# A change to a kernel

A Trainium2 kernel in raw Bass. Each change is traced through the code before it is run; then its result is given, and at the end why.

## The inputs

From the reference program:

~~~python
D_MODEL = 2048
BATCH = 1
SEQ = 256
DEPTH = 2
CHUNK = 64
N_MIXERS = 2
N_A = (DEPTH + 1) // 2
N_B = DEPTH // 2
RMS_EPS = 1e-6
A_HEAD = 64
A_HEADS = D_MODEL // A_HEAD
A_DECAY_LORA = max(32, int(round(1.8 * D_MODEL ** 0.5 / 32)) * 32)
A_AAA_LORA = max(32, int(round(1.8 * D_MODEL ** 0.5 / 32)) * 32)
A_MV_LORA = max(32, int(round(1.3 * D_MODEL ** 0.5 / 32)) * 32)
A_GATE_LORA = max(32, int(round(0.6 * D_MODEL ** 0.8 / 32)) * 32)
A_GN_EPS = A_HEAD * 1e-5
B_HEADS = 16
B_HEAD_DIM = 128
B_KV_RANK = 512
B_IDX_HEADS = 8
B_IDX_DIM = 128
TOPK_MAX = 256
Q_BLOCK = 128
B_Q_W = B_HEADS * B_HEAD_DIM
B_QI_W = B_IDX_HEADS * B_IDX_DIM
B_IN_W = B_Q_W + B_KV_RANK + B_QI_W + B_IDX_DIM + B_IDX_HEADS
B_SCALE = B_HEAD_DIM ** -0.5
B_IDX_W_SCALE = (B_IDX_HEADS ** -0.5) * (B_IDX_DIM ** -0.5)
D_FF = ((8 * D_MODEL // 3 + 255) // 256) * 256
kernel_name = 'hybrid_rwkv7_dsa_adaln_encoder'
~~~

The reference program's inputs, by name, type and shape:

~~~text
x: float32 [1, 256, 2048]
c: float32 [1, 2048]
ada_w: float32 [2, 2048, 12288]
ada_b: float32 [2, 12288]
a_mu: float32 [1, 6, 2048]
a_w_rkv: float32 [1, 3, 2048, 2048]
a_w0: float32 [1, 2048]
a_w1: float32 [1, 2048, 96]
a_w2: float32 [1, 96, 2048]
a_a0: float32 [1, 2048]
a_a1: float32 [1, 2048, 96]
a_a2: float32 [1, 96, 2048]
a_v0: float32 [0, 2048]
a_v1: float32 [0, 2048, 64]
a_v2: float32 [0, 64, 2048]
a_g1: float32 [1, 2048, 256]
a_g2: float32 [1, 256, 2048]
a_k_k: float32 [1, 2048]
a_k_a: float32 [1, 2048]
a_r_k: float32 [1, 32, 64]
a_ln_w: float32 [1, 2048]
a_ln_b: float32 [1, 2048]
a_w_o: float32 [1, 2048, 2048]
b_w_in: float32 [1, 2048, 3720]
b_kv_norm: float32 [1, 512]
b_kidx_norm: float32 [1, 128]
b_w_uk: float32 [1, 16, 128, 512]
b_w_uv: float32 [1, 16, 512, 128]
b_w_o: float32 [1, 2048, 2048]
f_w1: float32 [2, 2048, 5632]
f_w3: float32 [2, 2048, 5632]
f_w2: float32 [2, 5632, 2048]
final_norm: float32 [2048]
~~~

## The kernel

This version passes the check below. Parts that the changes do not touch are left out, as marked.

~~~python
from contextlib import ExitStack
import concourse.bass as bass
from concourse import mybir
P = 128
T = 256
D = 2048
KT = D // P
FF = 5632
FT = FF // P
HD = 64
C = 64
NC = T // C
COLS = 256
UK = 4
UNIT = UK * COLS
RAW, SPL = 8, 4
# ... lines 17 to 33 left out
MUL, ADD, SUB, MAX = ALU.mult, ALU.add, ALU.subtract, ALU.max
# ... lines 35 to 41 left out
ARMED = frozenset(LINEAR_ARMED + HEADS_ARMED)
def one(name):
    return 1 if name in ARMED else 0
# ... lines 45 to 51 stand in the diff
        self.small = prog.small
    def dve_start(self, dve):
        pass
    def dve_end(self, dve):
        pass
    def act(self, act, i, g, used):
        self.small_out(act, i, g, used)
    def small_out(self, act, i, g, used):
        p = self.p
        act.wait_ge(p.s("unit_used"), i * 8 + used)
        act.wait_ge(p.s(f"group_taken{g}"), i + (self.c0 + 1))
        p.nc.scalar.activation(self.small[:, g], p.ps[:, 2 * g:2 * g + 2, T:2 * T], ACT.Copy).then_inc(p.s(f"small_out{g}"), 1)
    def halves_added(self, dve, i, g, out):
        p = self.p
        dve.wait_ge(p.s(f"small_out{g}"), i + (self.c0 + 1))
        p.nc.vector.tensor_tensor(out, p.ps[:, 2 * g:2 * g + 2, 0:T], self.small[:, g], ADD).then_inc(p.s(f"group_taken{g}"), 1)
class Normed:
    def __init__(self, prog, shift, scale):
        self.p, self.shift, self.scale = prog, shift, scale
        self.n0, self.t0, self.a0 = prog.norms, prog.normed, KT * prog.acts
        self.x0 = prog.gateds
        prog.norms += 1
        prog.normed += KT
        prog.acts += 1
# ... lines 76 to 80 left out
        for piece in (self.shift, self.scale):
# ... lines 82 to 84 left out
    def first(self, dve, k):
# ... lines 86 to 88 left out
        at = 16 * self.scale + k
# ... lines 90 to 94 left out
        at = 16 * self.shift + k
# ... lines 96 to 99 left out
        at = 16 * self.shift + k
        p.nc.vector.scalar_tensor_tensor(p.act_lo[:, k, :], p.nt[:, k % 4, :], p.mod[:, at:at + 1],
                                         p.act_hi[:, k, :].bitcast(F32), ADD, SUB).then_inc(p.s("act_ready"), 1)
class Mixed:
    def __init__(self, prog, mu, dst):
        self.p, self.mu, self.hi, self.lo = prog, mu, dst[:, :, 0, :], dst[:, :, 1, :]
        self.m0, self.a0 = prog.mixes, KT * prog.acts
        prog.mixes += KT
        prog.acts += 1
# ... lines 109 to 129 left out
    def first(self, dve, k):
# ... lines 131 to 143 left out
    def pe_wait(self, pe, tiles):
        pe.wait_ge(self.p.s("act_ready"), self.a0 + tiles)
    def beside_act(self, act, i, g):
        for b in range(2):
            self.m1(act, i * 4 + (2 * g + b), b)
        for b in range(2):
            self.copy(act, i * 4 + (2 * g + b), 2 * g + b)
    def beside_dve(self, dve, i, g):
        for b in range(2):
            k = i * 4 + (2 * g + b)
            dve.wait_ge(self.p.s("act_ready"), k + (self.a0 - 3))
            self.mix(dve, k, b, self.p.mixf[:, 2 * g + b:2 * g + b + 1, :])
        for b in range(2):
            self.low(dve, i * 4 + (2 * g + b), 2 * g + b)
class MixedWhole:
    def __init__(self, prog, inputs):
        self.p, self.inputs, self.m0 = prog, inputs, prog.mixes
        prog.mixes += KT * len(inputs)
# ... lines 162 to 177 left out
    def beside_act(self, act, i, g):
        for mu, tiles, k, step, c in self.steps(i, g):
            self.act_one(act, mu, k, step, c)
    def beside_dve(self, dve, i, g):
        for mu, tiles, k, step, c in self.steps(i, g):
            self.dve_one(dve, mu, tiles, k, step, c)
class ToScratch(Evac):
    has_pool = True
    def __init__(self, prog, quantity, n):
        super().__init__(prog)
        self.q, self.n = quantity, n
    def dve(self, dve, i, g, used):
        p = self.p
        if not (isinstance(i, int) and i + self.c0 == 0):
            dve.wait_ge(p.s(f"stored{g}"), i * 16 + 16 * self.c0)
        self.halves_added(dve, i, g, p.stg[g][:])
    def pool(self, pool):
        p = self.p
        with pool.Fori(0, self.n) as i:
            for g in range(2):
                pool.wait_ge(p.s(f"group_taken{g}"), i + (self.c0 + 2))
                pool.dma_start(p.scr[self.q, bass.ds(i * 4 + 2 * g, 2)].rearrange("m p t -> p m t"),
                               p.stg[g][:]).then_inc(p.s(f"stored{g}"), 16)
class AddGated(Evac):
# ... lines 202 to 216 stand in the diff
        if not self.squares:
# ... lines 218 to 225 stand in the diff
        self.halves_added(dve, i, g, p.gsum[:, g])
        dve.wait_ge(p.s(f"group_taken{g}"), i + (self.c0 + 2))
        for b in range(2):
            m = i * 4 + (2 * g + b)
            last = p.nc.vector.scalar_tensor_tensor(p.x[:, bass.ds(m, 1), :], p.gsum[:, g, b:b + 1, :],
                                                    p.mod[:, bass.ds(m + 16 * self.gate, 1)], p.x[:, bass.ds(m, 1), :], MUL, ADD)
# ... lines 232 to 240 stand in the diff
        self.c = prog.glus
        prog.glus += n
    def act(self, act, i, g, used):
        p, nc, s = self.p, self.p.nc, self.p.s
        self.small_out(act, i, g, used)
        if g == 0:
            act.wait_ge(s("group_taken0"), i + (self.c0 + 2))
            act.wait_ge(s("hidden"), i + (self.c + 1))
            nc.scalar.activation(p.sig[:], p.sgt[:], ACT.Sigmoid).then_inc(s("sigmoid"), 1)
        else:
            act.wait_ge(s("hidden"), i + (self.c + 2))
            nc.scalar.activation(p.hid_hi[:, bass.ds(i * 2, 2), :], p.hf[:], ACT.Copy).then_inc(s("hid_hi"), 1)
    def dve(self, dve, i, g, used):
# ... lines 254 to 257 left out
        else:
            dve.wait_ge(s("sigmoid"), i + (self.c + 1))
            nc.vector.tensor_tensor(p.sgt[:], p.sgt[:], p.sig[:], MUL).then_inc(s("silu"), 1)
            dve.wait_ge(s("hid_lo"), i + (self.c + 1))
            self.halves_added(dve, i, 1, p.hf[:])
            dve.wait_ge(s("silu"), i + (self.c + 1))
            dve.wait_ge(s("group_taken1"), i + (self.c0 + 2))
            nc.vector.tensor_tensor(p.hf[:], p.sgt[:], p.hf[:], MUL).then_inc(s("hidden"), 1)
            dve.wait_ge(s("hidden"), i + (self.c + 2))
            dve.wait_ge(s("hid_hi"), i + (self.c + 1))
            nc.vector.tensor_tensor(p.hid_lo[:, bass.ds(i * 2, 2), :], p.hf[:], p.hid_hi[:, bass.ds(i * 2, 2), :].bitcast(F32),
                                    SUB).then_inc(s("hid_lo"), 1)
    def pe_wait(self, pe, tiles):
        pe.wait_ge(self.p.s("hid_lo"), self.c + 1 + (tiles + 1) // 2)
class ToProj(Evac):
    def __init__(self, prog):
        super().__init__(prog)
        self.small = prog.small_beside_proj
    def dve(self, dve, i, g, used):
        p = self.p
        self.halves_added(dve, i, g, p.proj[:, bass.ds(i * 4 + 2 * g, 2), :])
    def dve_end(self, dve):
        p = self.p
        for g in range(2):
            dve.wait_ge(p.s(f"group_taken{g}"), p.cgs_of_proj)
# ... lines 283 to 293 stand in the diff
        self.s0, self.p0, self.c0 = p.split_units, p.pairs, p.cgs
        p.split_units += 8 * n
        p.pairs += n
        p.cgs += n
        self.split_before, p.split_ahead = p.split_ahead, bool(following and "size" in following)
        self.ahead = following["size"] if p.split_ahead else None
        self.stretches, self.sums, at = [], {}, 0
        if p.rows_done is not None:
            self.sums[0], p.rows_done = p.take_piece(p.rows_done), None
        for lo, hi, a in ada:
# ... lines 304 to 315 left out
    def over(self, eng, lo, hi, body):
        if hi - lo == 1:
            body(lo)
# ... lines 319 to 324 stand in the diff
            p.load_unit(sp, u, self.phase["source"](0, u))
        def raw_pair(i, source, a, r):
            for u in range(RAW):
                if source is not None:
                    sp.wait_ge(s("unit_split"), i * 8 + (self.s0 + u + 1))
# ... lines 330 to 332 left out
        for lo, hi, a in self.stretches:
            self.over(sp, lo, min(hi, n - 1), lambda i: raw_pair(i, lambda i, u: self.phase["source"](i + 1, u), a, i - lo))
        lo, hi, a = self.stretches[-1]
        raw_pair(n - 1, (lambda i, u: self.following["source"](0, u)) if self.following else None, a, n - 1 - lo)
    def scalar(self, act):
        p, s0, p0, size, n = self.p, self.s0, self.p0, self.size, self.n
        prepare, evac = self.prepare, self.evac
        for u in range(4):
# ... lines 341 to 348 stand in the diff
                for k in range(4 * u, 4 * u + 2):
                    prepare.high(act, k)
        if prepare:
# ... lines 352 to 357 stand in the diff
                p.split_hi(act, i, u, s0, p0, size)
            if piece is not None:
                p.ada_row_out(act, *piece)
# ... lines 361 to 363 left out
        def body(i, piece=None):
            half(i, piece)
            for u in range(4):
                p.split_hi(act, i + 1, u, s0, p0, size)
# ... lines 368 to 378 stand in the diff
        self.over(act, at, n - 1, body)
        half(n - 1, self.sums.get(n - 1))
# ... lines 381 to 387 stand in the diff
        p, s0, size, n = self.p, self.s0, self.size, self.n
# ... lines 389 to 396 stand in the diff
                else:
                    for k in range(4 * u - 2, 4 * u):
                        prepare.low(dve, k)
                for k in range(4 * u, 4 * u + 4):
                    prepare.first(dve, k)
                    if k >= 4 * u + 2:
                        prepare.low(dve, k - 2)
        if prepare:
# ... lines 405 to 410 stand in the diff
                for u in range(4, 7):
                    p.split_lo(dve, i, u, s0, size)
                if piece is not None:
# ... lines 414 to 424 left out
                for u in range(4):
                    if a is not None and u == 3:
                        p.ada_add(dve, a, i - lo, 1)
                    if not tail:
# ... lines 429 to 439 stand in the diff
            if hi == n and first < n:
                body(n - 1, True)
        evac.dve_end(dve)
    def tensor(self, pe):
        p, s, n, kt = self.p, self.p.s, self.n, self.kt
# ... lines 445 to 451 stand in the diff
                    u = 4 * g + q
                    if u == 5 and piece is not None:
                        p.ada_turn(pe, *piece)
# ... lines 455 to 478 stand in the diff
    has_pool = True
    inner = ((0, (0, 1), 8, 96, (4,), 1), (2, (2, 3, 4, 5), 4, 256, (6, 7), 2), (1, (6, 7), 8, 96, (5,), 3))
    groups = [(q, n + t) for n in range(0, 8, 2) for q in range(2) for t in range(2)] + [(2, n) for n in range(8)]
    first = 4
    def __init__(self, prog, following):
        self.p, self.following = prog, following
        self.p0, self.n0, self.units, self.c0 = prog.pairs, prog.natives, prog.split_units, prog.cgs
        self.m0 = prog.mixes - 2 * KT
        prog.pairs += 2
        prog.natives += 16
        self.mixed = MixedWhole(prog, [(4, prog.lmix[1])])
        I = prog.i
        self.w2, self.a2, self.g2 = I["a_w2"][0], I["a_a2"][0], I["a_g2"][0].rearrange("(k p) n -> p k n", p=P)
        self.taken_first, self.groups_taken = len(self.groups) - 8, 3 + len(self.groups)
# ... lines 493 to 503 left out
    def sync(self, sp):
        p, s = self.p, self.p.s
        for u in range(RAW):
            sp.wait_ge(s("native_used"), self.n0 + u + 1)
# ... lines 508 to 530 left out
        p, nc, s, ps = self.p, self.p.nc, self.p.s, self.p.ps
# ... lines 532 to 561 left out
        p, nc, s, ps = self.p, self.p.nc, self.p.s, self.p.ps
# ... lines 563 to 580 left out
    def tensor(self, pe):
        p, nc, s, ps = self.p, self.p.nc, self.p.s, self.p.ps
        for n, units, kt, cols, banks, done in self.inner:
            for u in units:
                pe.wait_ge(s(f"unit_loaded{u}"), 16 * (self.p0 + 1))
                w = p.raw[:, u, 0:kt * cols].rearrange("p (k n) -> p k n", k=kt)
                k0 = (u - units[0]) * kt
# ... lines 588 to 603 left out
class Prologue:
    has_pool = True
    slots = 6
    rows_bank, sums_bank = (7, 5, 7, 5), 4
    units = [(q, piece, kk) for q in range(4) for kk in range(4) for piece in range(2)]
    last = 2
# ... lines 610 to 613 left out
    def __init__(self, prog, mixed, first):
# ... lines 615 to 617 left out
        I = prog.i
# ... lines 619 to 646 left out
    def pe_wait(self, pe, tiles):
        self.mixed.pe_wait(pe, tiles)
    def sync(self, sp):
        p, s, I = self.p, self.p.s, self.p.i
# ... lines 651 to 655 left out
        for n, (q, piece, kk) in enumerate(self.units):
# ... lines 657 to 721 left out
    def scalar(self, act):
        p, nc, s, ps = self.p, self.p.nc, self.p.s, self.p.ps
        act.wait_ge(s("c_loaded"), 16)
        nc.scalar.activation(p.tmp[:, 0, 0:KT], p.sc[:], ACT.Sigmoid).then_inc(s("first_scalar"), 1)
# ... lines 726 to 733 left out
        for k in range(KT):
            if k >= 2:
                self.after_square(act, k - 2)
            nc.scalar.activation(p.tmp[:, k % 2, :], p.x[:, k, :], ACT.Square).then_inc(s("first_scalar"), 1)
        p.rstd_from_sums(act, 0)
        for q in range(3):
# ... lines 740 to 746 stand in the diff
            nc.scalar.activation(p.hpad[:, k, 1:T + 1], p.hpad[:, k, 1:T + 1], ACT.Identity, scale=p.mod[:, 16 + k:17 + k],
                                 bias=p.mod[:, k:k + 1]).then_inc(s("first_scalar"), 1)
# ... lines 749 to 757 left out
    def vector(self, dve):
        p, nc, s, ps = self.p, self.p.nc, self.p.s, self.p.ps
        self.after_scalar(dve, "sigmoid", 1)
        nc.vector.tensor_tensor(p.sc[:], p.sc[:], p.tmp[:, 0, 0:KT], MUL).then_inc(s("first_vector"), 1)
        self.after_turn(dve, 0)
        for n, (t, r, at) in enumerate(self.tables):
# ... lines 764 to 771 left out
        for piece in range(1, 12, 3):
            at = slice(PV_ADA + 16 * piece, PV_ADA + 16 * piece + 16)
            nc.vector.tensor_scalar(p.pv[:, at], p.pv[:, at], 1.0, None, ADD).then_inc(s("first_vector"), 1)
# ... lines 775 to 792 left out
        q, piece, kk = self.units[n]
# ... lines 794 to 808 left out
        for piece in range(2):
# ... lines 810 to 827 left out
        q, piece, kk = self.units[n]
# ... lines 829 to 838 left out
    def row_out(self, act, q):
        p = self.p
        self.after_part(act, 8 * q + 7)
        if q:
            act.wait_ge(p.s("ada_summed"), q)
        p.nc.scalar.activation(p.stg[1][0:1].rearrange("p a t -> p (a t)"), p.ps[0:1, self.rows_bank[q], :], ACT.Copy).then_inc(p.s("row_out"), 1)
    def sums(self, pe, q):
# ... lines 846 to 857 left out
    def squares(self, pe, ks):
# ... lines 859 to 863 left out
    def tensor(self, pe):
        p, nc, s, ps = self.p, self.p.nc, self.p.s, self.p.ps
        pe.wait_ge(s("made"), self.ident_made)
        pe.wait_ge(s("rows_loaded"), 16 * len(self.rows))
        for n, (t, r, at) in enumerate(self.tables):
# ... lines 869 to 882 left out
        for n in range(1, len(self.units) - self.last, 2):
            self.part(pe, n)
            if n % 8 == 1 and n > 1:
                self.sums(pe, n // 8 - 1)
            if n in (1, 3):
                self.squares(pe, range(8) if n == 1 else range(8, KT))
# ... lines 889 to 901 stand in the diff
class IndexKey:
    has_pool = True
    def __init__(self, prog, following):
        self.p, self.following = prog, following
        self.s0, self.p0 = prog.split_units, prog.pairs
        prog.split_units += 8
        prog.pairs += 1
        self.n = 2 * 136
        self.rows, prog.rows_done = prog.take_piece(prog.rows_done), None
    def sync(self, sp):
        p = self.p
        sp.wait_ge(p.s("cleared"), 1)
        for u in range(RAW):
            sp.wait_ge(p.s("unit_split"), self.s0 + u + 1)
            p.load_unit(sp, u, self.following["source"](0, u))
    def scalar(self, act):
        p = self.p
        act.wait_ge(p.s("cleared"), 1)
        for u in range(RAW):
            p.split_hi(act, 0, u, self.s0, self.p0, self.n)
        act.wait_ge(p.s("unit_used"), self.s0 + 8)
        p.nc.scalar.activation(p.small_beside_proj[:, 0], p.ps[:, 4:6, T:2 * T], ACT.Copy).then_inc(p.s("key_small"), 1)
        p.ada_row_out(act, *self.rows)
    def vector(self, dve):
        p = self.p
        dve.wait_ge(p.s("cleared"), 1)
# ... lines 928 to 941 left out
        pool.sem_inc(self.p.s("cleared"), 1)
class Attention:
    has_pool = False
# ... lines 945 to 947 left out
    def __init__(self, prog):
        self.p = prog
        self.n = HEADS // 2
        self.units = prog.split_units
        self.rows = 160
        prog.rows_done = 10
# ... lines 954 to 957 left out
    def pe_wait(self, pe, tiles):
        pe.wait_ge(self.p.s("o_lo"), tiles + 1)
# ... lines 960 to 970 left out
    def scalar(self, act):
        p, nc, s, ps, A = self.p, self.p.nc, self.p.s, self.p.ps, self.p.A
        nc.scalar.preload_act_table_set("natural_log_exp_and_others")
        for c in (4, 0, 1, 2, 3):
# ... lines 975 to 981 left out
            src = p.proj[:, 16 + c, :] if c < 4 else p.kiw[:, 0, :]
# ... lines 983 to 988 left out
        for kt in range(2):
# ... lines 990 to 1012 left out
        def body(i, more):
# ... lines 1014 to 1042 left out
    def vector(self, dve):
        p, nc, s, ps, A = self.p, self.p.nc, self.p.s, self.p.ps, self.p.A
# ... lines 1045 to 1069 left out
        for n in range(TOPK // 8):
            for qt in range(2):
                src = (p.wrk if n else p.sco)[:, qt, 0:width[qt]]
# ... lines 1073 to 1075 left out
            for qt in range(2):
                src = (p.wrk if n else p.sco)[:, qt, 0:width[qt]]
# ... lines 1078 to 1111 left out
    def tensor(self, pe):
        p, nc, s, ps, A = self.p, self.p.nc, self.p.s, self.p.ps, self.p.A
# ... lines 1114 to 1122 left out
        for kt in range(2):
# ... lines 1124 to 1156 left out
        def body(i, more):
# ... lines 1158 to 1192 left out
class Final:
    has_pool = False
    def __init__(self, prog):
        self.p, self.n0, self.x0 = prog, prog.norms, prog.gateds
# ... lines 1197 to 1237 left out
class Stage:
    has_pool = False
    def __init__(self, sync, scalar, vector, tensor):
        self.sync, self.scalar, self.vector, self.tensor = sync, scalar, vector, tensor
class Program:
    def __init__(self, nc, ctx, ins, out):
# ... lines 1244 to 1247 left out
        self.pairs = 0
        self.cgs = 0
        self.natives = 0
# ... lines 1251 to 1258 stand in the diff
        self.spills = 0
        self.acts = 0
        self.ada_zeros = 0
# ... lines 1262 to 1267 left out
    def s(self, name):
        if name not in self.sems:
            self.sems[name] = self.nc.alloc_semaphore(name)
        return self.sems[name]
# ... lines 1272 to 1275 left out
    def arm(self, eng, names):
        for name in names:
            eng.sem_inc(self.s(name), 1)
    def layout(self):
        nc = self.nc
        at = [16512]
        def place(name, shape, dt=F32, offset=None):
            size = 4
# ... lines 1284 to 1291 left out
        self.whi, o_split = place("whi", [P, SPL, UNIT], F32R)
        self.wlo, _ = place("wlo", [P, SPL, UNIT], F32R)
# ... lines 1294 to 1302 left out
        self.hid_hi, self.hid_lo = self.hid[:, :, 0, :], self.hid[:, :, 1, :]
        o_hid2 = o_hid + KT * T * 4
        square = lambda name: place(name, [P, P])[0]
        self.ident, self.ones, self.blk = square("ident"), square("ones"), square("blk")
# ... lines 1307 to 1316 left out
        self.mod, _ = place("mod", [P, 192])
# ... lines 1318 to 1320 left out
        self.tmp, _ = place("tmp", [P, 2, T])
# ... lines 1322 to 1337 left out
        self.sqacc = v("sqacc", [P, 2, T], o_u + 8192)
# ... lines 1339 to 1347 left out
        def rw(name, shape):
            size = 4
# ... lines 1350 to 1391 left out
        self.ps = self.ctx.enter_context(nc.psum_tensor("ps", [P, 8, 512], F32))
        self.scr = nc.dram_tensor("scr", [6, KT, P, T], F32, kind="Internal").ap()
    def unit_sources(self, w, kt=UK):
        view = w.rearrange("(k p) n -> p k n", p=P)
        def source(i, u):
            g, q = u // 4, u % 4
            return view[:, q * kt:(q + 1) * kt, bass.ds(i * (2 * COLS) + g * COLS, COLS)], (kt, COLS)
        return source
# ... lines 1400 to 1413 left out
    def split_hi(self, act, i, u, s0, p0, n):
        act.wait_ge(self.s(f"unit_loaded{u}"), i * 16 + 16 * (p0 + 1))
        v = s0 + u - SPL + 1
        if not (isinstance(i, int) and i * 8 + v <= 0):
            act.wait_ge(self.s("unit_used"), i * 8 + v)
        self.nc.scalar.activation(self.whi[:, u % SPL, 0:n], self.raw[:, u, 0:n], ACT.Copy).then_inc(self.s("hi_ready"), 1)
    def split_lo(self, dve, i, u, s0, n):
# ... lines 1421 to 1427 stand in the diff
        for b, (c0, c1) in enumerate(blocks):
            o = self.ps[0:c1 - c0, banks[b], :]
            for kk in range(kt):
# ... lines 1431 to 1436 stand in the diff
        if len(src.shape) == 3:
            dst = dst.rearrange("p (k n) -> p k n", k=src.shape[1])
        sp.dma_start(dst, src).then_inc(self.s(f"ada_loaded{slot}"), 16)
# ... lines 1440 to 1445 left out
    def ada_zero(self, dve):
        self.ada_zeros += 1
        self.nc.vector.memset(self.ada_acc[:], 0.0).then_inc(self.s("ada_zeroed"), 1)
        dve.wait_ge(self.s("ada_zeroed"), self.ada_zeros)
    def ada_add(self, dve, a, r, j):
        dve.wait_ge(self.s(f"ada_loaded{j % 2}"), r * 16 + 16 * ((a - 32 + j) // 2 + 1))
        dve.wait_ge(self.s("ada_added"), r * 2 + (a + j))
        self.nc.vector.scalar_tensor_tensor(self.ada_acc[:], self.ada_ring[:, j % 2, :], self.sc[:, bass.ds(r * 2 + (a % 16 + j), 1)],
                                            self.ada_acc[:], MUL, ADD).then_inc(self.s("ada_added"), 1)
# ... lines 1455 to 1458 left out
    def ada_sum(self, pe, piece, n, r):
        pe.wait_ge(self.s("ada_added"), 16 * (piece + 1))
        if r > 1:
            pe.wait_ge(self.s("row_copied"), r - 1)
        for j in range(4):
            last = self.nc.tensor.matmul(self.ps[32 * j:32 * j + 32, 7, :], self.ones[:, 0:32], self.ada_acc[:, j * 512:(j + 1) * 512],
                                         start=True, stop=True, skip_group_check=True)
        last.then_inc(self.s("row_summed"), 1)
    def row_of(self, piece):
        return self.ada_acc[:, 0:512] if piece == 2 else self.row[:]
    def ada_row_out(self, act, piece, n, r):
        act.wait_ge(self.s("row_summed"), r)
        act.wait_ge(self.s("ada_summed"), n - 1)
        self.nc.scalar.activation(self.row_of(piece), self.ps[:, 7, :], ACT.Copy).then_inc(self.s("row_copied"), 1)
    def ada_turn(self, pe, piece, n, r):
        pe.wait_ge(self.s("row_copied"), r)
        pe.wait_ge(self.s("mod_ready"), n - 1)
        for m in range(4):
            last = self.nc.tensor.transpose(self.ps[:, 6, m * P:(m + 1) * P], self.row_of(piece)[:, m * P:(m + 1) * P], self.ident[:])
        last.then_inc(self.s("ada_summed"), 1)
    def ada_free(self, dve, piece, n, r):
        dve.wait_ge(self.s("row_summed"), r)
    def ada_finish(self, dve, piece, n, r):
        dve.wait_ge(self.s("ada_summed"), n)
        sl = slice(16 * piece, 16 * piece + 16)
        bias = self.pv[:, PV_ADA + 16 * piece:PV_ADA + 16 * piece + 16].rearrange("p (j m) -> p j m", j=4)
        sums = self.ps[:, 6, :].rearrange("p (m j r) -> p j m r", m=4, j=4)[:, :, :, 0]
        self.nc.vector.tensor_tensor(self.mod[:, sl].rearrange("p (j m) -> p j m", j=4), sums, bias, ADD).then_inc(self.s("mod_ready"), 1)
        self.mods[piece] = n
    def mod_wait(self, eng, piece):
# ... lines 1489 to 1497 stand in the diff
        act.wait_ge(s("sum_square"), n0 + 1)
        nc.scalar.activation(self.rstd[:], self.ps[:, 6, 0:T], ACT.Ln, scale=1.0 / D, bias=self.cst[:, 0:1]).then_inc(s("ln_ms"), 1)
        act.wait_ge(s("ln_ms"), n0 + 1)
        nc.scalar.activation(self.rstd[:], self.rstd[:], ACT.Exp, scale=-0.5).then_inc(s("rstd"), 1)
    def together(self, *phases):
        with self.nc.Block(no_gpsimd_drain=not any(p.has_pool for p in phases)) as block:
# ... lines 1504 to 1525 left out
    def rwkv(self, loras):
        nc, s, ps, R = self.nc, self.mixing_sem, self.ps, self.R
# ... lines 1528 to 1573 left out
        def sync(sp):
# ... lines 1575 to 1588 left out
            def body(i, more):
                for u in range(3 * LOADS // 4, LOADS):
                    ada(i, u)
                for u in range(2):
                    ada(i + 1, u)
                gates(i)
                if more:
                    tiles(i + 2)
                for u in range(2, 3 * LOADS // 4):
                    ada(i + 1, u)
# ... lines 1599 to 1615 left out
        def scalar(act):
# ... lines 1617 to 1670 left out
            def evac(i, name, dst, b):
# ... lines 1672 to 1714 left out
            gate = loras.taken_first
# ... lines 1716 to 1908 left out
        def tensor(pe):
# ... lines 1910 to 1933 left out
            def pairs(j, q, b, lhsT):
# ... lines 1935 to 2055 left out
            gate = loras.taken_first
# ... lines 2057 to 2080 left out
    def ffn(self, layer, pieces, following):
        I = self.i
# ... lines 2083 to 2085 left out
        phases = []
        for t0, nt in runs:
            def up(i, u, t0=t0):
# ... lines 2089 to 2092 left out
        linears, up = [], None
        for n, (phase, pairs, kt) in enumerate(phases):
            after = phases[n + 1][0] if n + 1 < len(phases) else following
# ... lines 2096 to 2102 stand in the diff
        return linears
    def ffn_first(self, layer):
        w1, w3 = (self.i[n][layer].rearrange("(k p) n -> p k n", p=P) for n in ("f_w1", "f_w3"))
# ... lines 2106 to 2115 stand in the diff
                return (w1 if u < 2 else a1)[:, (u % 2) * 8:(u % 2 + 1) * 8, :], (8, 96)
            return g1[:, (u - 2) * 4:(u - 1) * 4, :], (4, 256)
        w_o = dict(source=self.unit_sources(I["a_w_o"][0]))
        halves = (self.act, self.hid, self.act)
        mixed = Mixed(self, 0, halves[0])
        arriving = Prologue(self, mixed, rkv[0])
        phases, before = [arriving], arriving
        for q in range(3):
# ... lines 2124 to 2134 stand in the diff
            return
        local = self.mixing_only | {"first_rows_stored", "rows_stored", "gate_stored", "lora_in", "lora_out",
                                    "lora_taken", "native_used"} | set(PROLOGUE_ONLY)
# ... lines 2138 to 2151 stand in the diff
        phases.append(heads)
        phases.append(Linear(self, b_w_o, 4, self.ffn_first(1), hid, None, AddGated(self, 8, True), [(1, 4, 176)], ready=heads))
        phases += self.ffn(1, [[(1, 6, 182)]] + [()] * 5, None)
# ... lines 2155 to 2179 left out
~~~

## The check

Each version is built for the chip and then run in the instruction-level simulator with its race detector on. The run must end, and the outputs must be finite and agree with the reference within bounds. A version can fail by a data race, a semaphore race, a deadlock, NaN or inf, wrong values, a read of memory that it has not written, or a refusal by the build. The simulator fills memory that was never written with NaN and refuses most reads of bytes that still belong to an earlier tile.

## Change 1, to the kernel above

~~~diff
--- before.py
+++ after.py
@@ -45,7 +45,7 @@
 def chunks(ap):
     return ap.rearrange("p (c t) -> p c t", c=NC)
 class Evac:
-    has_pool = False
+    has_pool, by_tile = False, False
     def __init__(self, prog):
         self.p = prog
         self.c0 = prog.cgs
@@ -202,15 +202,19 @@
     def __init__(self, prog, gate, squares=False):
         super().__init__(prog)
         self.gate, self.squares = gate, squares
+        self.by_tile = squares
         self.g0 = prog.gateds
-        prog.gateds += 8
+        prog.gateds += 9 if squares else 8
         if squares:
-            self.q0 = prog.squares
-            prog.squares += 8
+            self.n = 4
+            self.q0, self.d0 = prog.squares, prog.square_sums
+            self.norm = prog.square_sums // 7
+            prog.squares += 9
+            prog.square_sums += 7
     def dve_start(self, dve):
         if self.squares:
             self.p.nc.vector.memset(self.p.sqacc[:], 0.0).then_inc(self.p.s("sums_zeroed"), 1)
-            dve.wait_ge(self.p.s("sums_zeroed"), self.q0 // 8 + 1)
+            dve.wait_ge(self.p.s("sums_zeroed"), self.norm + 1)
         self.p.mod_wait(dve, self.gate)
     def act(self, act, i, g, used):
         self.small_out(act, i, g, used)
@@ -218,8 +222,8 @@
             return
         p = self.p
         act.wait_ge(p.s("x_added"), i * 2 + (self.g0 + g + 1))
-        if not (isinstance(i, int) and i * 2 + self.q0 + g == 0):
-            act.wait_ge(p.s("square_added"), i * 2 + (self.q0 + g))
+        if not (isinstance(i, int) and i * 2 + self.d0 + g == 0):
+            act.wait_ge(p.s("square_added"), i * 2 + (self.d0 + g))
         p.nc.scalar.activation(p.tmp[:], p.x[:, bass.ds(i * 4 + 2 * g, 2), :], ACT.Square).then_inc(p.s("squared"), 1)
     def dve(self, dve, i, g, used):
         p = self.p
@@ -232,9 +236,29 @@
         last.then_inc(p.s("x_added"), 1)
         if self.squares:
             dve.wait_ge(p.s("squared"), i * 2 + (self.q0 + g + 1))
-            if not (isinstance(i, int) and i * 2 + self.q0 + g == 0):
-                dve.wait_ge(p.s("square_added"), i * 2 + (self.q0 + g))
+            if not (isinstance(i, int) and i * 2 + self.d0 + g == 0):
+                dve.wait_ge(p.s("square_added"), i * 2 + (self.d0 + g))
             p.nc.vector.tensor_tensor(p.sqacc[:], p.sqacc[:], p.tmp[:], ADD).then_inc(p.s("square_added"), 1)
+    def last_act(self, act):
+        p = self.p
+        act.wait_ge(p.s("square_added"), self.d0 + 7)
+        for b in range(2):
+            act.wait_ge(p.s("x_added"), self.g0 + 8 + b)
+            p.nc.scalar.activation(p.tmp[:, b, :], p.x[:, 4 * self.n - 2 + b, :], ACT.Square).then_inc(p.s("squared"), 1)
+        act.sem_inc(p.s("small_out1"), 1)
+        act.sem_inc(p.s("group_taken1"), 1)
+    def last_dve(self, dve, used):
+        p = self.p
+        for b in range(2):
+            m = 4 * self.n - 2 + b
+            gate, x = p.mod[:, 16 * self.gate + m:16 * self.gate + m + 1], p.x[:, m, :]
+            if b == 0:
+                dve.wait_ge(p.s("tile_done"), self.norm + 1)
+            else:
+                dve.wait_ge(p.s("unit_used"), (self.n - 1) * 8 + used)
+            p.nc.vector.scalar_tensor_tensor(x, p.ps[:, 2 + b, 0:T], gate, x, MUL, ADD).then_inc(p.s("half_gated"), 1)
+            dve.wait_ge(p.s("half_gated"), 2 * self.norm + b + 1)
+            p.nc.vector.scalar_tensor_tensor(x, p.ps[:, 2 + b, T:2 * T], gate, x, MUL, ADD).then_inc(p.s("x_added"), 1)
 class Glu(Evac):
     def __init__(self, prog, n):
         super().__init__(prog)
@@ -283,11 +307,20 @@
         dve.wait_ge(p.s("cleared"), 1)
         p.arm(dve, HEADS_ARMED)
         dve.sem_inc(p.s("proj_done"), 1)
+class Order:
+    def __init__(self, units):
+        self.units = units
+    def source(self, source):
+        return lambda i, u: source(i, self.units[u] if isinstance(i, int) and i == 0 else u)
+    def done(self, g):
+        return max(n for n, u in enumerate(self.units) if u // 4 == g) + 1
+GROUPS_LAST = Order((0, 4, 1, 5, 2, 6, 3, 7))
+ENTRY = Order((0, 1, 2, 4, 5, 6, 3, 7))
 class Linear:
     def __init__(self, prog, phase, n, following, act_src, prepare=None, evac=None, ada=(), kt=UK, first_loaded=RAW, beside=(),
-                 ready=None, arriving=None):
+                 ready=None, arriving=None, order=None):
         p = self.p = prog
-        self.arriving = arriving
+        self.arriving, self.order = arriving, order
         self.phase, self.n, self.following, self.act_src, self.prepare, self.evac = phase, n, following, act_src, prepare, evac
         self.kt, self.first_loaded, self.beside, self.ready = kt, first_loaded, beside, ready
         self.has_pool, self.size = evac.has_pool, kt * COLS
@@ -319,6 +352,10 @@
         elif hi > lo:
             with eng.Fori(lo, hi) as i:
                 body(i)
+    def split_beside(self, u):
+        if self.prepare and self.order:
+            return {2: (3,), 3: (4, 5)}.get(u, ())
+        return (u,) if u == 3 or not self.split_before else ()
     def sync(self, sp):
         p, s, n = self.p, self.p.s, self.n
         for u in range(self.first_loaded, RAW):
@@ -341,8 +378,8 @@
             if prepare and u:
                 for k in range(4 * u - 2, 4 * u):
                     prepare.high(act, k)
-            if u == 3 or not self.split_before:
-                p.split_hi(act, 0, u, s0, p0, size)
+            for v in self.split_beside(u):
+                p.split_hi(act, 0, v, s0, p0, size)
             if prepare:
                 if u == 0:
                     prepare.act_head(act)
@@ -352,6 +389,9 @@
             for k in range(KT - 2, KT):
                 prepare.high(act, k)
         if self.arriving:
+            self.arriving.last_row_act(act)
+            for u in range(4, 6):
+                p.split_hi(act, 0, u, s0, p0, size)
             self.arriving.last_quarter_act(act)
         def half(i, piece=None):
             for u in range(4, 8):
@@ -368,11 +408,28 @@
             evac.act(act, i, 1, s0 + 8)
             for m in self.beside:
                 m.beside_act(act, i, 1)
-        if s0 == 0:
+        def ordered(piece=None):
+            for u in range(6, 8):
+                p.split_hi(act, 0, u, s0, p0, size)
+            if piece is not None:
+                p.ada_row_out(act, *piece)
+            for u in range(2):
+                p.split_hi(act, 1, u, s0, p0, size)
+            evac.act(act, 0, 0, s0 + self.order.done(0))
+            for m in self.beside:
+                m.beside_act(act, 0, 0)
+            for u in range(2, 4):
+                p.split_hi(act, 1, u, s0, p0, size)
+            evac.act(act, 0, 1, s0 + self.order.done(1))
+            for m in self.beside:
+                m.beside_act(act, 0, 1)
+        if self.order:
+            ordered(self.sums.get(0))
+        elif s0 == 0:
             body(0)
-        at = 0 if s0 else 1
+        at = 1 if self.order or s0 == 0 else 0
         for b in sorted(self.sums):
-            if b < n - 1:
+            if at <= b < n - 1:
                 self.over(act, at, b, body)
                 body(b, self.sums[b])
                 at = b + 1
@@ -381,7 +438,10 @@
         if self.ahead:
             for u in range(3):
                 p.split_hi(act, n, u, s0, p0, self.ahead)
-        evac.act(act, n - 1, 1, s0 + 8)
+        if evac.by_tile:
+            evac.last_act(act)
+        else:
+            evac.act(act, n - 1, 1, s0 + 8)
         for m in self.beside:
             m.beside_act(act, n - 1, 1)
     def vector(self, dve):
@@ -389,8 +449,8 @@
         prepare, evac = self.prepare, self.evac
         evac.dve_start(dve)
         for u in range(4):
-            if u == 3 or not self.split_before:
-                p.split_lo(dve, 0, u, s0, size)
+            for v in self.split_beside(u):
+                p.split_lo(dve, 0, v, s0, size)
             if prepare:
                 if u == 0:
                     prepare.dve_head(dve)
@@ -405,6 +465,8 @@
             for k in range(KT - 2, KT):
                 prepare.low(dve, k)
         if self.arriving:
+            self.arriving.last_rows_dve(dve)
+            p.split_lo(dve, 0, 4, s0, size)
             self.arriving.last_quarter_dve(dve)
         for lo, hi, a in self.stretches:
             def body(i, tail=False, piece=None):
@@ -429,11 +491,42 @@
                         p.split_lo(dve, i + 1, u, s0, size)
                     elif self.ahead and u < 3:
                         p.split_lo(dve, n, u, s0, self.ahead)
-                evac.dve(dve, i, 1, s0 + 8)
+                if tail and evac.by_tile:
+                    evac.last_dve(dve, s0 + 8)
+                else:
+                    evac.dve(dve, i, 1, s0 + 8)
                 for m in self.beside:
                     m.beside_dve(dve, i, 1)
+            def ordered(piece=None):
+                done = self.order.done
+                for u in range(5 if self.arriving else 6, 7):
+                    p.split_lo(dve, 0, u, s0, size)
+                if piece is not None:
+                    p.ada_free(dve, *piece)
+                if a is not None:
+                    if a % 16 == 0:
+                        p.ada_zero(dve)
+                    p.ada_add(dve, a, 0, 0)
+                p.split_lo(dve, 0, 7, s0, size)
+                if piece is not None:
+                    p.ada_finish(dve, *piece)
+                for u in range(2):
+                    p.split_lo(dve, 1, u, s0, size)
+                evac.dve(dve, 0, 0, s0 + done(0))
+                for m in self.beside:
+                    m.beside_dve(dve, 0, 0)
+                p.split_lo(dve, 1, 2, s0, size)
+                if a is not None:
+                    p.ada_add(dve, a, 0, 1)
+                p.split_lo(dve, 1, 3, s0, size)
+                evac.dve(dve, 0, 1, s0 + done(1))
+                for m in self.beside:
+                    m.beside_dve(dve, 0, 1)
             first = lo
-            if lo in self.sums or (a is not None and a % 16 == 0):
+            if self.order and lo == 0:
+                ordered(self.sums.get(0))
+                first = 1
+            elif lo in self.sums or (a is not None and a % 16 == 0):
                 body(lo, lo == n - 1, self.sums.get(lo))
                 first = lo + 1
             self.over(dve, first, min(hi, n - 1), lambda i: body(i))
@@ -445,7 +538,28 @@
         prepare, ready = self.prepare, self.ready
         if prepare:
             prepare.pe_head(pe)
-        def body(i, piece=None, starts=False):
+        def ordered(piece=None):
+            for n, u in enumerate(self.order.units):
+                g, q = u // 4, u % 4
+                if n == 2 and self.arriving:
+                    self.arriving.last_rows_pe(pe)
+                if q == 0:
+                    pe.wait_ge(s(f"group_taken{g}"), self.c0 + 1)
+                if n == 5 and piece is not None:
+                    p.ada_turn(pe, *piece)
+                pe.wait_ge(s("unit_split"), self.s0 + n + 1)
+                if prepare and n == 0:
+                    p.multiply_ready(pe, prepare.a0, n, kt, 4 * kt, self.act_src, (2 * g, 2 * g + 1)).then_inc(s("unit_used"), 1)
+                    continue
+                if prepare:
+                    pe.wait_ge(s("act_ready"), prepare.a0 + kt * (q + 1))
+                if ready:
+                    ready.pe_wait(pe, kt * (q + 1))
+                p.multiply(n, kt, kt * q, 4 * kt, COLS, ((0, P), (P, 2 * P)), self.act_src,
+                           (2 * g, 2 * g + 1)).then_inc(s("unit_used"), 1)
+                if n == 3 and piece is not None:
+                    p.ada_sum(pe, *piece)
+        def body(i, piece=None, starts=False, ends=False):
             for g in range(2):
                 pe.wait_ge(s(f"group_taken{g}"), i + (self.c0 + 1))
                 for q in range(4):
@@ -455,24 +569,29 @@
                     pe.wait_ge(s("unit_split"), i * 8 + (self.s0 + u + 1))
                     if prepare and g == 0:
                         pe.wait_ge(s("act_ready"), prepare.a0 + kt * (q + 1))
-                    if self.arriving and g == 0 and q == 3 and starts:
-                        self.arriving.last_quarter_pe(pe)
                     if ready and g == 0 and starts:
                         ready.pe_wait(pe, kt * (q + 1))
                     p.multiply(u, kt, kt * q, 4 * kt, COLS, ((0, P), (P, 2 * P)), self.act_src,
-                               (2 * g, 2 * g + 1)).then_inc(s("unit_used"), 1)
+                               (2 * g, 2 * g + 1), "tile_done" if ends and u == 7 else None).then_inc(s("unit_used"), 1)
                 if g == 0 and piece is not None:
                     p.ada_sum(pe, *piece)
         at = 0
-        if ready or 0 in self.sums:
+        if self.order:
+            ordered(self.sums.get(0))
+            at = 1
+        elif ready or 0 in self.sums:
             body(0, self.sums.get(0), True)
             at = 1
         for b in sorted(self.sums):
             if b:
                 self.over(pe, at, b, body)
-                body(b, self.sums[b])
+                body(b, self.sums[b], ends=self.evac.by_tile and b == n - 1)
                 at = b + 1
-        self.over(pe, at, n, body)
+        if self.evac.by_tile and at < n:
+            self.over(pe, at, n - 1, body)
+            body(n - 1, ends=True)
+        else:
+            self.over(pe, at, n, body)
     def pool(self, pool):
         self.evac.pool(pool)
 class Loras:
@@ -740,7 +859,8 @@
             self.quarter_act(act, q)
     def quarter_act(self, act, q):
         p, nc, s, m = self.p, self.p.nc, self.p.s, self.mixed
-        self.row_out(act, q)
+        if q < 3:
+            self.row_out(act, q)
         self.after_vector(act, "normed", KT)
         act.wait_ge(s("mod_ready"), q + 1)
         for k in (4 * q, 4 * q + 2):
@@ -889,13 +1009,16 @@
                 if n == 3:
                     self.after_square(pe, KT - 1)
                     pe.sem_inc(s("sum_square"), 1)
+    def last_row_act(self, act):
+        self.row_out(act, 3)
     def last_quarter_act(self, act):
         self.quarter_act(act, 3)
-    def last_quarter_dve(self, dve):
+    def last_rows_dve(self, dve):
         for n in range(len(self.units) - self.last, len(self.units), 2):
             self.add_part(dve, n)
+    def last_quarter_dve(self, dve):
         self.quarter_dve(dve, 3)
-    def last_quarter_pe(self, pe):
+    def last_rows_pe(self, pe):
         for n in range(len(self.units) - self.last + 1, len(self.units), 2):
             self.part(pe, n)
         self.sums(pe, 3)
@@ -1251,8 +1374,7 @@
         self.norms = 0
         self.normed = 0
         self.split_ahead = False
-        self.squares_at = [0, 8, 16, 24, 32]
-        self.squares = 0
+        self.squares = self.square_sums = 0
         self.glus = 0
         self.gateds = 0
         self.mixes = 0
@@ -1421,7 +1543,7 @@
         dve.wait_ge(self.s("hi_ready"), i * 8 + (s0 + u + 1))
         self.nc.vector.tensor_tensor(self.wlo[:, u % SPL, 0:n], self.raw[:, u, 0:n],
                                      self.whi[:, u % SPL, 0:n].bitcast(F32), SUB).then_inc(self.s("unit_split"), 1)
-    def multiply(self, u, kt, k0, ktotal, cols, blocks, src, banks):
+    def multiply(self, u, kt, k0, ktotal, cols, blocks, src, banks, tile_done=None):
         last = None
         hi = self.whi[:, u % SPL, 0:kt * cols].rearrange("p (k n) -> p k n", k=kt)
         lo = self.wlo[:, u % SPL, 0:kt * cols].rearrange("p (k n) -> p k n", k=kt)
@@ -1431,6 +1553,18 @@
                 k = k0 + kk
                 self.nc.tensor.matmul(o, hi[:, kk, c0:c1], src[:, k].rearrange("p a t -> p (a t)"), start=k == 0, stop=False)
                 last = self.nc.tensor.matmul(o[:, T:2 * T], lo[:, kk, c0:c1], src[:, k, 0, :], start=False, stop=k == ktotal - 1)
+            if tile_done and b == 0:
+                last.then_inc(self.s(tile_done), 1)
+        return last
+    def multiply_ready(self, pe, a0, u, kt, ktotal, src, banks):
+        hi = self.whi[:, u % SPL, 0:kt * COLS].rearrange("p (k n) -> p k n", k=kt)
+        lo = self.wlo[:, u % SPL, 0:kt * COLS].rearrange("p (k n) -> p k n", k=kt)
+        for k in range(kt):
+            pe.wait_ge(self.s("act_ready"), a0 + k + 1)
+            for b in range(2):
+                o, c = self.ps[:, banks[b], :], slice(b * P, (b + 1) * P)
+                self.nc.tensor.matmul(o, hi[:, k, c], src[:, k].rearrange("p a t -> p (a t)"), start=k == 0, stop=False)
+                last = self.nc.tensor.matmul(o[:, T:2 * T], lo[:, k, c], src[:, k, 0, :], start=False, stop=k == ktotal - 1)
         return last
     def ada_load(self, sp, src, slot):
         dst = self.ada_ring[:, slot]
@@ -1489,9 +1623,12 @@
         if piece in self.mods:
             eng.wait_ge(self.s("mod_ready"), self.mods[piece])
     def sum_squares(self, pe, n0):
-        pe.wait_ge(self.s("square_added"), self.squares_at[n0])
+        pe.wait_ge(self.s("square_added"), 7 * n0)
         for b in range(2):
-            last = self.nc.tensor.matmul(self.ps[:, 6, 0:T], self.ones[:], self.sqacc[:, b, :], start=b == 0, stop=b == 1)
+            self.nc.tensor.matmul(self.ps[:, 6, 0:T], self.ones[:], self.sqacc[:, b, :], start=b == 0, stop=False)
+        for b in range(2):
+            pe.wait_ge(self.s("squared"), 9 * n0 - 1 + b)
+            last = self.nc.tensor.matmul(self.ps[:, 6, 0:T], self.ones[:], self.tmp[:, b, :], start=False, stop=b == 1)
         last.then_inc(self.s("sum_square"), 1)
     def rstd_from_sums(self, act, n0):
         nc, s = self.nc, self.s
@@ -2096,7 +2233,7 @@
             if n % 2 == 0:
                 prepare = None if n else Normed(self, 6 * layer + 3, 6 * layer + 4)
                 up = Glu(self, pairs)
-                linears.append(Linear(self, phase, pairs, after, self.act, prepare, up, pieces[n]))
+                linears.append(Linear(self, phase, pairs, after, self.act, prepare, up, pieces[n], order=None if n else GROUPS_LAST))
             else:
                 linears.append(Linear(self, phase, pairs, after, self.hid, None, AddGated(self, 6 * layer + 5, n == 5),
                                       pieces[n], kt, ready=up))
@@ -2106,10 +2243,11 @@
         def up(i, u):
             q = u % 4
             return (w1 if u < 4 else w3)[:, q * UK:(q + 1) * UK, bass.ds(i * COLS, COLS)], (UK, COLS)
-        return dict(source=up, size=UNIT)
+        return dict(source=GROUPS_LAST.source(up), size=UNIT)
     def build(self):
         I = self.i
         rkv = [dict(source=self.unit_sources(I["a_w_rkv"][0, q]), size=UNIT) for q in range(3)]
+        rkv[0]["source"] = ENTRY.source(rkv[0]["source"])
         w1, a1, g1 = (I[n][0].rearrange("(k p) n -> p k n", p=P) for n in ("a_w1", "a_a1", "a_g1"))
         def lora_inner(i, u):
             if u < 2 or u >= 6:
@@ -2124,11 +2262,11 @@
             after = Mixed(self, (2, 3)[q], halves[q + 1]) if q < 2 else MixedWhole(self, [(1, self.lmix[0]), (5, self.lmix[2])])
             phases.append(Linear(self, rkv[q], 4, rkv[q + 1] if q < 2 else dict(source=lora_inner), halves[q], None,
                                  ToScratch(self, q, 4), ([(2, 4, 32)], [(0, 4, 36)], [(0, 2, 44)])[q], beside=(after,), ready=before,
-                                 arriving=None if q else arriving))
+                                 arriving=None if q else arriving, order=None if q else ENTRY))
             before = after
         loras = Loras(self, w_o)
         phases += [loras, self.rwkv(loras)]
-        for name in ("squared", "square_added", "sums_zeroed", "x_added", "normed", "sigmoid", "silu", "hid_hi", "cleared", "row_summed", "row_copied"):
+        for name in ("squared", "square_added", "sums_zeroed", "x_added", "normed", "sigmoid", "silu", "hid_hi", "cleared", "row_summed", "row_copied", "tile_done", "half_gated"):
             self.s(name)
         self.together(*phases)
         if self.stop in (1, 2):
@@ -2138,14 +2276,14 @@
         self.nc.clear_and_free_semaphores([self.sems.pop(n) for n in sorted(local)])
         hid = self.hid
         w_in = I["b_w_in"][0]
-        dsa_in = dict(source=self.unit_sources(w_in[:, 0:3584]), size=UNIT)
+        dsa_in = dict(source=GROUPS_LAST.source(self.unit_sources(w_in[:, 0:3584])), size=UNIT)
         tail_view = w_in.rearrange("(k p) n -> p k n", p=P)
         dsa_tail = dict(source=lambda i, u: (tail_view[:, 2 * u:2 * u + 2, 3584:3720], (2, 136)))
         b_w_o = dict(source=self.unit_sources(I["b_w_o"][0]))
         phases = [Linear(self, w_o, 4, self.ffn_first(0), hid, None, AddGated(self, 2, True), [(0, 4, 80)], first_loaded=EARLY)]
         phases += self.ffn(0, [[(1, 5, 88), (5, 8, 96)], [(0, 4, 102)], [(0, 1, 110), (1, 8, 112)], [(0, 1, 126), (1, 4, 128)],
                                [(0, 5, 134), (5, 6, 144)], [(0, 1, 146)]], dsa_in)
-        phases.append(Linear(self, dsa_in, 7, dsa_tail, self.act, Normed(self, 6, 7), ToProj(self), [(1, 7, 148)]))
+        phases.append(Linear(self, dsa_in, 7, dsa_tail, self.act, Normed(self, 6, 7), ToProj(self), [(1, 7, 148)], order=GROUPS_LAST))
         phases.append(IndexKey(self, b_w_o))
         self.cgs_of_proj = self.cgs + 1
         heads = Attention(self)
~~~

### Trace

1. Hunks in order.
- `Evac` gains `by_tile`. `AddGated` with squares counts 9 `x_added`, 9 `squared`, 7 `square_added`.
- `last_act` and `last_dve` replace the last group-1 evacuation (banks 2 and 3, `tmp`, x tiles 14 and 15, new `tile_done` and `half_gated`).
- `Order`, `GROUPS_LAST` and `ENTRY` permute the units of pair 0.
- `split_beside` and the `ordered` bodies on ACT, DVE and PE reorder splits and evacuations.
- `multiply` gains `tile_done`; `multiply_ready` is new. The Prologue's last row is divided into `last_row_act`, `last_rows_dve` and `last_rows_pe`.
- `sum_squares` adds two matmuls from `tmp`. The sources of rkv0, `ffn_first` and `dsa_in` are permuted.

2. Counts for squares. Groups (0,0) to (3,0) go the old way: 7 increments each of `x_added`, `squared` and `square_added`. `last_dve` adds `x_added` 8 and 9; `last_act` adds `squared` 8 and 9. These match `gateds += 9`, `squares += 9`, `square_sums += 7`. The second such Linear has q0=9, d0=7, norm=1. `sum_squares` at n0=1 waits `square_added` 7, then `squared` 8 and 9; at n0=2, 14, then 17 and 18. The Prologue gives `sum_square` its first increment, so n0=1 belongs to the Norm after the first squares Linear. The old list `[0, 8, 16, ...]` fits the same indexing.

3. Is `tmp` overwritten early? `last_act` waits `square_added` d0+7, by which time DVE has read `tmp` for the seventh sum. ACT then writes slots 0 and 1 after `x_added` g0+8 and g0+9. PE reads them after `squared`. The next printed `tmp` writer is a later `AddGated.act`, behind the normalisation that needs `sum_square`. The body of `Normed` is partly left out; its printed final step uses `nt`, not `tmp`.

4. `last_dve` by hand with n=4. For b=0, m=14 and bank 2; DVE waits `tile_done` norm+1. In `multiply` that increment sits on the last bank-2 matmul of unit 7, while PE goes on in bank 3, so the banks differ. For b=1, m=15 and bank 3, after `unit_used` s0+32. The Trainium skill's VectorE rule of one PSUM tensor input is kept: `ps` is one input, x is SBUF, and `gate` is a pointer scalar. The second pass over x waits `half_gated` 2·norm+b+1, which orders the read after the write.

5. Can PE refill banks 2 and 3 too early, now that ACT raises `group_taken1`? `act.sem_inc(p.s("group_taken1"), 1)` follows the ACT wait on `x_added` g0+9, which fires when DVE has finished its last read of bank 3. The skill warns that a sequencer increment does not wait for earlier engine work; here nothing of ACT's own needs protecting by it, because ACT no longer reads those banks in that group. The earlier DVE increment of `group_taken1` (i=2) precedes that `x_added`, so the two sources are ordered. The earlier `small_out1` increment was awaited by DVE before it too. Both totals stay at n per Linear.

6. Does PE raise `tile_done` exactly once per such Linear? `ends` is true only for the last pair: either through `b == n - 1` in `sums`, or through the explicit `body(n - 1, ends=True)`. For the down projection, `ready` runs body(0), `over` covers 1 and 2, and body(3) ends. One increment.

7. Orders. `GROUPS_LAST.done(0)` is 7 and done(1) is 8; ENTRY gives 7 and 8 as well. Raw slot n holds `units[n]` only for integer 0. Later pairs arrive through `source(i + 1, u)`, whose index is never 0, and pair 0 through `following["source"](0, u)`, or for rkv0 through the Prologue's own loads. PE multiplies slot n with k-block q of `units[n]`, writing banks (2g, 2g+1). Each group's q runs 0 to 3, so `start=k == 0` comes first in each bank. The groups interleave only across different banks, so neither clears the other's written bits.

8. Deadlock in the prepared order? Slots 0, 1 and 2 were split ahead, since each such Linear follows one whose `following` has "size". At u=2 slot 3 is split, needing `unit_used` s0. At u=3 ACT splits 4 and 5, needing s0+1 and s0+2. PE n=0 and n=1 need only activation tiles 0 to 3; DVE has written those at the latest in its u=1 round, and ACT's matching highs come earlier. PE n=1 also needs `group_taken1` from the preceding Linear, which `last_act` gave. DVE issues splits 4 and 5 at the same place. The cycle does not close.

9. `multiply_ready` waits tile by tile up to a0+4, then its last matmul carries `unit_used`. ACT overwrites `whi` only after that count, and DVE overwrites `wlo` only after the matching `hi_ready`, so the ring of four is kept.

10. Ordered tails. ACT splits 6 and 7, then (1,0) and (1,1), needing `unit_used` s0+5 and s0+6. It evacuates group 0 at s0+7, splits (1,2) and (1,3) at s0+7 and s0+8, and evacuates group 1. DVE follows the same sequence, and the generic body resumes at pair 1 with its four slots split. `Glu` on ACT waits `group_taken0` from `dve(0, 0)`, which comes before DVE's `split_lo(1, 2)`; no circle forms.

11. Prologue handover. PE runs n=0 and n=1 (tiles up to 8, from quarters 0 and 1), then `last_rows_pe`. ACT splits 0 to 3, then `row_out(3)` waits for part 31, then splits 4 and 5 at `unit_used` 1 and 2. DVE adds part 30, does `split_lo(4)`, then the quarter. PE `sums(3)` depends on the row and the additions, all issued earlier on their engines. Slots 3, 4 and 5 need at most 12 tiles; n=6 needs 16, after ACT's and DVE's quarter 3. Slot 5 on DVE and slot 6 on ACT come after that quarter, and nothing in the quarter needs them. Banks 2 and 3 are apart from row bank 5 and sums bank 4. The bodies of `part` and `sums` are left out.

12. Stretches: `ordered` covers pair 0 and sets `first = 1`; ACT filters with `at <= b`. In the ordered Linears the ada work starts at pair 1 or later, so no pair is done twice or missed.

13. Weighing. No printed line leads to a fault. The riskiest new access is DVE reading bank 2 while PE still works on the same unit, closed by `last.then_inc(self.s(tile_done), 1)` at b == 0. Next is ACT's release of `group_taken1`, closed by `act.wait_ge(p.s("x_added"), self.g0 + 8 + b)`. What remains is the two added semaphores, whose total cannot be formed, and hidden users of `tmp`. The forecast is a pass.

Verdict before the run: it passes the check (chance of passing: 80 in 100).

### Result

The version passed the check. It also gave the right result on a Trainium2 chip.

## Why change 1 passed

A near version failed with a semaphore race:

~~~text
SemaphoreRace: PE (I-19274) increments semaphore 185:tile_done from 0 to 1 but is not ordered after Pool (I-11586), which cleared it: on hardware the increment may land before that and be discarded.
~~~

From that version to this one:

~~~diff
--- before.py
+++ after.py
@@ -2267,5 +2267,5 @@
         loras = Loras(self, w_o)
         phases += [loras, self.rwkv(loras)]
-        for name in ("squared", "square_added", "sums_zeroed", "x_added", "normed", "sigmoid", "silu", "hid_hi", "cleared", "row_summed", "row_copied"):
+        for name in ("squared", "square_added", "sums_zeroed", "x_added", "normed", "sigmoid", "silu", "hid_hi", "cleared", "row_summed", "row_copied", "tile_done", "half_gated"):
             self.s(name)
         self.together(*phases)
~~~

The easiest break lies in when a semaphore is created. `def s(self, name)` allocates at first use, and `tile_done` and `half_gated` are first used in the Linears built after `self.nc.clear_and_free_semaphores([self.sems.pop(n) for n in sorted(local)])`. A name made there can get a number that was just freed.

The near version lacked both names in the tuple before `self.together(*phases)`; that is the only difference. Its message follows from it: PE (I-19274) increments `185:tile_done` from 0 to 1, unordered after Pool (I-11586), "which cleared it". Likely 185 was one of the freed numbers. The increment is `last.then_inc(self.s(tile_done), 1)` in `multiply`, and PE had no wait leading back to that clear.

The line that keeps it right is `for name in (... "tile_done", "half_gated"): self.s(name)`. It allocates both before the `local` semaphores are cleared and freed, so neither takes a cleared one. The rule, that an increment meant to come after a clear of its semaphore must be ordered after that clear or may be discarded, comes from the message; lazy allocation comes from the code. That `half_gated` alone would have failed is not run.

The other new risk, DVE reading bank 2 while PE fills bank 3, is closed by the `tile_done` wait.

The trace in hindsight. The forecast was right. Step 13 decided it, after steps 4 to 6 had closed the PSUM reads and releases. The recounts hold: `unit_used` s0+32, `squared` 8 and 9 then 17 and 18, done(0) 7 and done(1) 8 for both orders.

The trace missed the risk that broke the near version. Steps 4 and 6 checked the waits and counts of the two new semaphores, but step 13 weighed their allocation only as a total that "cannot be formed", and step 1 passed over the tuple that creates them early.

The result settles that total and the hidden users of `tmp`. Step 3 rested partly on the left-out body of `Normed`, step 11 on those of `part` and `sums`, step 12 on the left-out stretch lines.

To carry over. When a change adds semaphores to a kernel that allocates them by name at first use and frees a set midway, check whether each new name is first made after the clear; if so, it may take a cleared number and its increments need an order after that clear.
